# A change to a kernel

A Trainium2 kernel in raw Bass. Each change is traced through the code before it is run; then its result is given, and at the end why.

## The inputs

From the reference program:

~~~python
D_MODEL = 1024
BATCH = 1
SEQ = 256
DEPTH = 2
A_HEADS = 8
A_HEAD_DIM = 64
A_LATENT = 128
IDX_HEADS = 8
IDX_DIM = 32
TOPK_MAX = 256
Q_BLOCK = 128
R_HEADS = 4
R_DK = 128
R_DV = 128
R_CHUNK = 128
CONV_WIDTH = 31
P_HEADS = 8
P_NKEYS = 128
P_EXPERTS = P_NKEYS * P_NKEYS
P_QDIM = 256
P_TOPK = 16
P_TOKEN_BLOCK = 128
EPS = 1e-6
IN_SIZES = (A_HEADS * A_HEAD_DIM,
            A_LATENT,
            IDX_HEADS * IDX_DIM,
            IDX_DIM,
            IDX_HEADS,
            R_HEADS * R_DK,
            R_HEADS * R_DK,
            R_HEADS * R_DV,
            R_HEADS * R_DV)
W_IN_COLS = sum(IN_SIZES)
MIX_WIDTH = A_HEADS * A_HEAD_DIM + R_HEADS * R_DV
kernel_name = 'hybrid_dsa_retention_conformer_peer'
_drawn_inputs = setup_inputs
def setup_inputs(seed: int = 0) -> dict:
    key = jax.random.key(seed)
    ks = iter(jax.random.split(key, 32))
    n_even = (DEPTH + 1) // 2
    n_odd = DEPTH // 2
    D = D_MODEL
    def nrm(shape, scale):
        return jax.random.normal(next(ks), shape, jnp.float32) * scale
    def gain(shape):
        return 1.0 + nrm(shape, 0.01)
    return {
        'x': nrm((BATCH, SEQ, D), 1.0),
        'mix_norm_e': gain((n_even, D)),
        'w_in': nrm((n_even, D, W_IN_COLS), D ** -0.5),
        'kv_norm': gain((n_even, A_LATENT)),
        'w_uk': nrm((n_even, A_HEADS, A_LATENT, A_HEAD_DIM), A_HEAD_DIM ** -0.5),
        'w_uv': nrm((n_even, A_HEADS, A_LATENT, A_HEAD_DIM), A_LATENT ** -0.5),
        'w_o': nrm((n_even, MIX_WIDTH, D), MIX_WIDTH ** -0.5),
        'mix_norm_o': gain((n_odd, D)),
        'conv_w1': nrm((n_odd, D, 2 * D), D ** -0.5),
        'conv_b1': nrm((n_odd, 2 * D), 0.01),
        'conv_dw': nrm((n_odd, CONV_WIDTH, D), CONV_WIDTH ** -0.5),
        'conv_dw_b': nrm((n_odd, D), 0.01),
        'conv_ln_g': gain((n_odd, D)),
        'conv_ln_b': nrm((n_odd, D), 0.01),
        'conv_w2': nrm((n_odd, D, D), D ** -0.5),
        'conv_b2': nrm((n_odd, D), 0.01),
        'ffn_norm': gain((DEPTH, D)),
        'peer_wq': nrm((DEPTH, D, P_HEADS * P_QDIM), D ** -0.5),
        'peer_keys': nrm((DEPTH, 2, P_NKEYS, P_QDIM // 2), (P_QDIM // 2) ** -0.5),
        'peer_u': nrm((DEPTH, P_EXPERTS, D), D ** -0.5),
        'peer_v': nrm((DEPTH, P_EXPERTS, D), D ** -0.5),
        'final_norm': gain((D,)),
    }
def setup_inputs(seed=0):
    import zlib
    import numpy as np
    out = dict(_drawn_inputs(seed))
    spreads = {}
    factors = {'kv_norm': 8.0,
     'mix_norm_o': 8.0,
     'conv_b1': 8.0,
     'conv_dw_b': 5.412,
     'conv_ln_g': 8.0,
     'conv_ln_b': 8.0,
     'conv_b2': 7.175,
     'ffn_norm': 8.0,
     'peer_wq': 3.087,
     'peer_keys': 3.084,
     'peer_u': 3.387,
     'peer_v': 3.053,
     'final_norm': 5.512}
    for name, (base, spread) in spreads.items():
        noise = np.random.default_rng([zlib.crc32(name.encode()), seed]).standard_normal(out[name].shape)
        drawn = base * np.exp(spread * noise) if base else spread * noise
        out[name] = __import__('jax').numpy.asarray(drawn.astype(out[name].dtype))
    for name, factor in factors.items():
        out[name] = (out[name] * factor).astype(out[name].dtype)
    return out
~~~

## The kernel

This version passes the check below. Parts that the changes do not touch are left out, as marked.

~~~python
import concourse.bass as bass
from concourse import mybir
from contextlib import ExitStack
import numpy as np
P = 128
D = 1024
KD = D // P
TILES = 2
SEQ = TILES * P
LAYERS = 2
A_HEADS, A_DIM, LATENT = 8, 64, 128
I_HEADS, I_DIM = 8, 32
TOPK = SEQ // 4
R_HEADS, R_D = 4, 128
# ... lines 15 to 19 left out
C_QA = 0
C_CKV = C_QA + A_HEADS * A_DIM
C_QI = C_CKV + LATENT
C_KI = C_QI + I_HEADS * I_DIM
C_WI = C_KI + I_DIM
C_RQ = C_WI + I_HEADS
C_RK = C_RQ + R_HEADS * R_D
C_RV = C_RK + R_HEADS * R_D
C_RG = C_RV + R_HEADS * R_D
C_END = C_RG + R_HEADS * R_D
W_PARTS = [(C_CKV, C_RQ), (C_QA, C_CKV), (C_RQ, C_RK), (C_RK, C_RV), (C_RV, C_RG), (C_RG, C_END)]
RING = 16
AHEAD = 5
BATCH = 4
# ... lines 34 to 40 stand in the diff
LOWEST = -3e38
NORMS = [(0, 0), (0, 1), (1, 0), (1, 1), (2, 0), (3, 0), (2, 1), (3, 1), (4, 0), (4, 1)]
# ... lines 43 to 49 left out
CP_DW, CP_BA, CP_BG, CP_DWB, CP_G, CP_B = 0, KD * TAPS, KD * TAPS + KD, KD * TAPS + 2 * KD, KD * TAPS + 3 * KD, KD * TAPS + 4 * KD
CP = CP_B + KD
def hybrid_decoder_trunk_kernel(nc, x, gains, w_in, kv_norm, uk_t, uv_w, w_o, rot, decay,
# ... lines 53 to 63 left out
    with ctx:
        def sb(name, shape, dt=f32):
            return ctx.enter_context(nc.sbuf_tensor(name, shape, dt))
        def sem(name):
            return ctx.enter_context(nc.semaphore(name))
        ring = sb("ring", [P, RING, 2 * D])
        x_tok = sb("x_tok", [P, TILES, D])
        h_tok = sb("h_tok", [P, TILES, D])
        h_t = sb("h_t", [P, KD, P])
        gain = sb("gain", [P, 2, D])
        wbuf = sb("wbuf", [P, WBUF, KD, WCOLS])
        conv_buf = sb("conv_buf", [P, KD * (HIST + P) + KD * P])
# ... lines 76 to 109 left out
        ring_flat = ring[:, :, :].rearrange("p r c -> p (r c)")
        at = [0]
        def in_ring(*dims):
            n = int(np.prod(dims))
            v = ring_flat[:, at[0]:at[0] + n]
            at[0] += n
            names = "abcd"[:len(dims)]
            sizes = {names[i]: dims[i] for i in range(len(dims) - 1)}
            return v if len(dims) == 1 else v.rearrange(f"p ({' '.join(names)}) -> p {' '.join(names)}", **sizes)
        w_part = [in_ring(KD, b - a) for a, b in W_PARTS]
        w_end = at[0]
        at[0] = 0
# ... lines 122 to 142 stand in the diff
        rg = in_ring(TILES, R_HEADS * R_D)
        ukt_sb = in_ring(4, LATENT)
        uvw_sb = in_ring(A_HEADS * A_DIM)
        c_tok = in_ring(TILES, LATENT)
        c_t = in_ring(SEQ)
        wi = in_ring(TILES, I_HEADS)
        rot_sb = in_ring(2, SEQ)
        score = in_ring(TILES, SEQ)
# ... lines 151 to 156 stand in the diff
        kvg = in_diag[:, 2 * SEQ:2 * SEQ + LATENT]
        ckv_raw = in_diag[:, 3 * SEQ:3 * SEQ + TILES * LATENT].rearrange("p (t c) -> p t c", t=TILES)
# ... lines 159 to 170 left out
        side = ctx.enter_context(nc.psum_tensor("side", [P, 4, 512], f32))
        side_flat = side[:, :, :].rearrange("p b c -> p (b c)")
# ... lines 173 to 176 left out
        pm = ctx.enter_context(nc.psum_tensor("pm", [P, 4 * 512], f32))
        x_loaded = [sem(f"x_loaded{t}") for t in range(TILES)]
        w_in_loaded = [sem(f"w_in_loaded{i}") for i in range(len(W_PARTS))]
        rot_loaded, uk_loaded, small_loaded, decay_loaded = sem("rot_loaded"), sem("uk_loaded"), sem("small_loaded"), sem("decay_loaded")
        const_ready = sem("const_ready")
        gain_loaded = [sem(f"gain_loaded{i}") for i in range(2)]
        norm_root, h_ready, h_t_ps, h_t_ready = sem("norm_root"), sem("h_ready"), sem("h_t_ps"), sem("h_t_ready")
        x_ready = sem("x_ready")
        bias_added = sem("bias_added")
        proj_ps = sem("proj_ps")
        proj_read = [sem(f"proj_read{b}") for b in range(4)]
        ckv_root, c_ready, c_t_ps, c_t_ready = sem("ckv_root"), sem("c_ready"), sem("c_t_ps"), sem("c_t_ready")
# ... lines 189 to 194 stand in the diff
        ql_ps, ql_ready = sem("ql_ps"), sem("ql_ready")
        logit_ps, logit_ready, expo_ready, prob_ready = sem("logit_ps"), sem("logit_ready"), sem("attn_exp"), sem("prob_ready")
        p_t_ps, p_t_ready, o_ps, o_ready, a_ps, a_ready = (sem(n) for n in ("p_t_ps", "p_t_ready", "o_ps", "o_ready", "a_ps", "a_ready"))
        wo_ps, wo_read = sem("wo_ps"), sem("wo_read")
        w_loaded = [sem(f"w_loaded{i}") for i in range(WBUF)]
        q_ps, q_t_ready, s_ps, s_read, topk_on = sem("q_ps"), sem("q_t_ready"), sem("s_ps"), sem("s_read"), sem("topk_on")
        lead_ready, gate_exp, picks_ready = sem("lead_ready"), sem("gate_exp"), sem("picks_ready")
        gathered = [sem(f"gathered{r}") for r in range(RING)]
        idx_copied, may_gather = sem("idx_copied"), sem("may_gather")
        dots_ready, act_ready, diag_ready, v_added, v_multiplied = (sem(n) for n in ("dots_ready", "act_ready", "diag_ready", "v_added", "v_multiplied"))
        acc_closed = sem("acc_closed")
        pw_ps, sig_ready, glu_ready = sem("pw_ps"), sem("sig_ready"), sem("glu_ready")
        conv_steps, mu_ps, yc_ready, ysq_ready, var_ps, root_ready, u_ready, zsig_ready, z_ready = (
            sem(n) for n in ("conv_steps", "mu_ps", "yc_ready", "ysq_ready", "var_ps", "root_ready", "u_ready", "zsig_ready", "z_ready"))
# ... lines 209 to 222 stand in the diff
        def head_slot(h):
            return (h % 2) * 2 + h // 2
        PROJ = [("ckv", 0, 0), ("ckv", 1, 0), ("qi", 0, 0), ("ki", 0, 0), ("qi", 1, 0), ("ki", 1, 0), ("qa", 0, 1), ("c_t", 0, 0),
                ("rq", 0, 2), ("rk", 0, 3), ("rv", 0, 4), ("rg", 0, 5),
                ("qa", 1, 1), ("rq", 1, 2), ("rk", 1, 3), ("rv", 1, 4), ("rg", 1, 5)]
        def job_of(kind, i=0):
            return next(n for n, (k, j, _) in enumerate(PROJ) if (k, j) == (kind, i))
        @block.sync
        def _(sp):
            for t in range(TILES):
                sp.dma_start(x_tok[:, t, :], x[t * P:(t + 1) * P, :]).then_inc(x_loaded[t], 16)
            sp.dma_start(gain[:, 0, :], gains[0:1, :].broadcast_to([P, D])).then_inc(gain_loaded[0], 16)
            sp.dma_start(gain[:, 1, :], gains[0:1, :].broadcast_to([P, D])).then_inc(gain_loaded[1], 16)
            for i, (a, b) in enumerate(W_PARTS):
                sp.dma_start(w_part[i], w_in_v[:, :, a:b]).then_inc(w_in_loaded[i], 16)
                if i == 0:
                    sp.dma_start(kvg, kv_norm.broadcast_to([P, LATENT])).then_inc(uk_loaded, 16)
                    sp.dma_start(ukt_sb, uk_t).then_inc(uk_loaded, 16)
                    sp.dma_start(uvw_sb, uv_w).then_inc(uk_loaded, 16)
                    sp.dma_start(rot_sb, rot).then_inc(rot_loaded, 16)
                    sp.dma_start(decay_sb[0], decay[:, :, 0:P]).then_inc(decay_loaded, 16)
            sp.dma_start(keys_sb[:, :, :, :], keys_t).then_inc(small_loaded, 16)
            sp.dma_start(chan_sb[:, :], chan).then_inc(small_loaded, 16)
            def load_gain(kind, e):
                g = GAIN_LOADS.index((kind, e))
                user, of = GAIN_LOADS[g - 2]
                sp.wait_ge(h_ready if user == "norm" else bias_added, of + 1)
                row = gains[NORMS[e][0]:NORMS[e][0] + 1, :] if kind == "norm" else b2
                sp.dma_start(gain[:, g % 2, :], row.broadcast_to([P, D])).then_inc(gain_loaded[g % 2], 16)
            def multiplied(n):
# ... lines 253 to 260 left out
                for t, first in enumerate(W_CONV):
                    if first <= n < first + KD:
                        return pw_ps, t * KD + n - first + 1
                    if first + KD <= n < first + KD + 4:
                        return w2_ps, t * 4 + n - first - KD + 1
            def load_chunks(view, first, end, start=0):
                for c in range(start, end):
                    n = first + c
                    if n >= WBUF:
                        sp.wait_ge(*multiplied(n - WBUF))
                    else:
                        sp.wait_ge(ret_s_ready, 1)
                    sp.dma_start(wbuf[:, n % WBUF, :, :], view[:, :, c * WCOLS:(c + 1) * WCOLS]) \
                      .then_inc(w_loaded[n % WBUF], 16)
            load_gain("norm", 2)
            load_gain("norm", 3)
            load_chunks(w_o_v, W_O[0], 2)
            sp.wait_ge(proj_ps, job_of("qa", 1) + 1)
            sp.dma_start(decay_sb[1], decay).then_inc(decay_loaded, 16)
            load_chunks(w_o_v, W_O[0], 4, 2)
            load_chunks(wq_v[0], W_PHASE[0], 6)
            load_chunks(w_o_v, W_O[1], 4)
            load_chunks(wq_v[0], W_PHASE[0] + 4, P_HEADS, 6)
# ... lines 284 to 286 left out
            load_chunks(w1_v, W_CONV[0], KD)
            load_gain("norm", 5)
            load_chunks(w2_v, W_CONV[0] + KD, 4)
# ... lines 290 to 300 left out
            for t in range(TILES):
                sp.wait_ge(h_ready, FIN + t + 1)
                sp.dma_start(out[t * P:(t + 1) * P, :], h_tok[:, t, :]).then_inc(stored, 16)
            sp.wait_ge(stored, 16 * TILES)
        @block.gpsimd
        def _(pool):
            pool.memset(ident[:, :], 1.0)
            pool.memset(zeros[:, :], 0.0)
            pool.memset(mean_w[:, :], 1.0 / D)
            pool.memset(eps[:, :], EPS)
            pool.iota(iota16[:, :], [[1, P_TOP]], base=0, channel_multiplier=0,
                      allow_small_or_imprecise_dtypes=True).then_inc(const_ready, 1)
# ... lines 313 to 318 stand in the diff
                    pool.wait_ge(ready, t + 1)
                    pool.affine_select(out=src[:, t, 0:s], in_=src[:, t, 0:s], compare_op=ALU.is_ge, fill=fill,
                                       base=P * t, pattern=[[-1, s]], channel_multiplier=1).then_inc(done, 1)
            def gathers(p):
                layer, t = p // 2, p % 2
                rounds = PICKS // RING
                with pool.Fori(0, rounds // 2) as i:
                    for half in range(2):
# ... lines 327 to 333 left out
                        for r in range(RING):
                            freed = r0 * RING + r + 1
# ... lines 336 to 342 stand in the diff
                                pool.wait_ge(gathered[r - AHEAD + RING], i * 32 + 16 * r0)
                            pool.sem_inc(may_gather, 1)
# ... lines 345 to 350 stand in the diff
        def _(act):
            def norm(e):
# ... lines 353 to 357 left out
                act.activation(h_tok[:, t, :], x_tok[:, t, :], ACT.Square, accum_out=ss[:, e:e + 1])
                act.drain()
                act.activation(root[:, e:e + 1], ss[:, e:e + 1], ACT.Sqrt, bias=eps[:, :], scale=1.0 / D).then_inc(norm_root, 1)
            def keep_h_t(e, dst):
                act.wait_ge(h_t_ps, e + 1)
                act.copy(dst, norm_at(e).rearrange("p (k c) -> p k c", k=KD)).then_inc(h_t_ready, 1)
# ... lines 364 to 368 left out
            def read(kind, t):
                n = job_of(kind, t)
                act.wait_ge(proj_ps, n + 1)
# ... lines 372 to 374 left out
            def keep_latents(t):
                ps, done = read("ckv", t)
                act.copy(ckv_raw[:, t, :], ps[:, 0:LATENT])
                act.mul(wi[:, t, :].rearrange("p (a b) -> p a b", a=4),
                        ps[:, LATENT:LATENT + I_HEADS].rearrange("p (b a) -> p a b", a=4), I_HEADS ** -0.5).then_inc(done, 1)
# ... lines 380 to 382 left out
                act.activation(c_root[:, t:t + 1], c_ss[:, t:t + 1], ACT.Sqrt, bias=eps[:, :], scale=1.0 / LATENT).then_inc(ckv_root, 1)
            def keep_index(t):
                ps, done = read("qi", t)
                act.copy(qi_t[:, :, columns(t)], ps[:, 0:2 * P].rearrange("p (k c) -> p k c", k=2)).then_inc(done, 1)
                ps, done = read("ki", t)
                act.copy(ki_t[:, columns(t)], ps[:, 0:P]).then_inc(done, 1)
            def relu_index(t):
                s = P * (t + 1)
                act.wait_ge(idx_ps, t + 1)
                act.activation(rel[t].rearrange("p (a c) -> p a c", a=4), side[:, :, 0:2 * s], ACT.Relu).then_inc(rel_ready, 1)
            def keep_qa(t):
                ps, done = read("qa", t)
                act.copy(qa_t[:, :, columns(t)], ps[:, :].rearrange("p (k c) -> p k c", k=4)).then_inc(done, 1)
            def keep_rv(t):
                ps, done = read("rv", t)
                act.copy(rv[:, t, :], ps[:, :]).then_inc(done, 1)
            def gate_of_retention(t):
                n = job_of("rg", t)
                act.wait_ge(proj_ps, n + 1)
                act.activation(rg[:, t, :], pm[:, (n % 4) * 512:(n % 4) * 512 + 512], ACT.Sigmoid).then_inc(rg_sig, 1)
            def root_of_group_norm(t):
                g = slice(t * R_HEADS, (t + 1) * R_HEADS)
                act.wait_ge(gn_var, t + 1)
                act.activation(gn_root[:, g], gn_mv[:, g, 1:2].rearrange("p g s -> p (g s)"), ACT.Sqrt, bias=eps[:, :]).then_inc(gn_rooted, 1)
            def keep_retained(t):
                act.wait_ge(b_t_ps, t + 1)
                act.copy(mix_t[t][:, 4:8, :], b_t_at[t].rearrange("p (k c) -> p k c", k=4)).then_inc(b_t_ready, 1)
            def keep_absorbed(t):
                act.wait_ge(ql_ps, t + 1)
                act.copy(ql_t[t].rearrange("p (b c) -> p b c", b=2), absorbed_ps[t]).then_inc(ql_ready, 1)
            def exp_logits(t):
                act.wait_ge(logit_ready, t + 1)
                act.activation(logit[t], logit[t], ACT.Exp).then_inc(expo_ready, 1)
# ... lines 416 to 424 stand in the diff
            keep_latents(1)
# ... lines 426 to 428 left out
            keep_qa(0)
# ... lines 430 to 449 stand in the diff
                u = p * P_HEADS + b
# ... lines 451 to 481 left out
            def gate_of_glu(t, n):
                c = n % 4
                act.wait_ge(pw_ps, t * KD + n + 1)
                act.wait_ge(glu_ready, t * KD + n + 1)
                act.activation(gate_sig[:, c, :], pm[:, c * 512 + P:c * 512 + 2 * P], ACT.Sigmoid,
                               bias=chan_sb[:, CP_BG + n:CP_BG + n + 1]).then_inc(sig_ready, 1)
            def conv_norm(t):
# ... lines 489 to 491 left out
                act.activation(rstd_y[:, :], pm[:, P:2 * P], ACT.Sqrt, bias=eps[:, :]).then_inc(root_ready, 1)
                act.wait_ge(u_ready, t + 1)
# ... lines 494 to 504 stand in the diff
            expert_round(0, 0)
# ... lines 506 to 540 left out
        def _(dve):
# ... lines 542 to 562 left out
            def rotary(t, j):
                n = job_of(("rq", "rk")[j], t)
                dve.wait_ge(proj_ps, n + 1)
                dve.wait_ge(rot_loaded, 16)
                ps = pm[:, (n % 4) * 512:(n % 4) * 512 + 512].rearrange("p (i a c) -> p i a c", i=2, a=2)
                tok = slice(t * P, (t + 1) * P)
                cos, sin = (rot_sb[:, w, tok].unsqueeze(1).broadcast_to([P, 2, P]) for w in range(2))
                for a in range(2):
                    dve.tensor_tensor(rot_cos[:, a, :, :], ps[:, :, a, :], cos, ALU.mult)
                    last = dve.tensor_tensor(rot_sin[:, a, :, :], ps[:, :, 1 - a, :], sin, ALU.mult)
                last.then_inc(proj_read[n % 4], 1)
                dve.drain()
                dve.tensor_tensor(rqk[:, j, :, 0, tok], rot_cos[:, 0, :, :], rot_sin[:, 0, :, :], ALU.subtract)
                dve.tensor_tensor(rqk[:, j, :, 1, tok], rot_cos[:, 1, :, :], rot_sin[:, 1, :, :], ALU.add).then_inc(rot_ready, 1)
                dve.drain()
            def swish_of_retention(t):
                n = job_of("rg", t)
                dve.wait_ge(rg_sig, t + 1)
                dve.tensor_tensor(rg[:, t, :], pm[:, (n % 4) * 512:(n % 4) * 512 + 512], rg[:, t, :], ALU.mult) \
                    .then_inc(proj_read[n % 4], 1)
# ... lines 583 to 590 left out
            def take_top(t):
                s = P * (t + 1)
                dve.wait_ge(causal_ready, t + 1)
                for _ in range(TOPK // 8):
                    dve.max(best8, score[:, t, 0:s])
                    dve.drain()
                    dve.match_replace(score[:, t, 0:s], best8, score[:, t, 0:s], TAKEN)
                    dve.drain()
                dve.tensor_scalar(mask[:, t, 0:s], score[:, t, 0:s], TAKEN, OFF, ALU.not_equal, ALU.mult).then_inc(taken_ready, 1)
            def decay_scores(t):
                dve.wait_ge(ret_s_ps, t + 1)
                dve.wait_ge(decay_loaded, 16 * (t + 1))
                w = P * (t + 1)
                dve.tensor_tensor(s_t[t].rearrange("p (b h) c -> p b h c", b=2),
                                  retention_ps[t][:, :, 0:2 * w].rearrange("p b (h c) -> p b h c", h=2),
                                  decay_sb[t].rearrange("p (b h) c -> p b h c", b=2), ALU.mult).then_inc(ret_s_ready, 1)
            def group_norm(t):
                ps = retained_ps[t]
                of_tile = slice(t * R_HEADS, (t + 1) * R_HEADS)
                dve.wait_ge(ret_ps, t + 1)
                for h in range(R_HEADS):
                    dve.bn_stats(gn_stat[:, t * R_HEADS + h, :], ps[:, h * R_D:(h + 1) * R_D])
                dve.drain()
                for h in range(R_HEADS):
                    last = dve.bn_aggr(gn_mv[:, t * R_HEADS + h, :], gn_stat[:, t * R_HEADS + h, :])
                last.then_inc(gn_var, 1)
                dve.wait_ge(gn_rooted, t + 1)
                dve.reciprocal(gn_rstd[:, of_tile], gn_root[:, of_tile])
                dve.drain()
                for h in range(R_HEADS):
                    g = t * R_HEADS + h
                    dve.tensor_scalar(b_tok[t][:, h * R_D:(h + 1) * R_D], ps[:, h * R_D:(h + 1) * R_D],
                                      gn_mv[:, g, 0:1], gn_rstd[:, g:g + 1], ALU.subtract, ALU.mult)
                dve.drain()
                dve.tensor_tensor(b_tok[t], b_tok[t], rg[:, t, :], ALU.mult).then_inc(b_ready, 1)
            def logits(t):
                s = P * (t + 1)
                lg = logit[t].rearrange("p (h s) -> p h s", h=A_HEADS)
                dve.wait_ge(logit_ps, t + 1)
                dve.wait_ge(mask_ready, t + 1)
                dve.scalar_tensor_tensor(out=lg, in0=logits_at[t].rearrange("p (h s) -> p h s", h=A_HEADS),
                                         scalar=A_DIM ** -0.5, in1=mask[:, t, 0:s].unsqueeze(1).broadcast_to([P, A_HEADS, s]),
                                         op0=ALU.mult, op1=ALU.add)
                dve.drain()
                dve.tensor_reduce(row_max, lg, AX.X, ALU.max)
                dve.drain()
                dve.tensor_tensor(lg, lg, row_max.unsqueeze(2).broadcast_to([P, A_HEADS, s]), ALU.subtract).then_inc(logit_ready, 1)
            def probs(t):
                s = P * (t + 1)
                lg = logit[t].rearrange("p (h s) -> p h s", h=A_HEADS)
                dve.wait_ge(expo_ready, t + 1)
                dve.tensor_reduce(row_sum, lg, AX.X, ALU.add)
                dve.drain()
                dve.reciprocal(row_inv, row_sum)
                dve.drain()
                dve.tensor_tensor(lg, lg, row_inv.unsqueeze(2).broadcast_to([P, A_HEADS, s]), ALU.mult).then_inc(prob_ready, 1)
                dve.drain()
# ... lines 648 to 652 left out
                    dve.drain().then_inc(x_ready, 1)
            index_scores(0)
# ... lines 655 to 673 stand in the diff
                t, pair = p % 2, range(2)
                both = [(b, j) for b in pair for j in range(2)]
                side = {(b, j): ps_s[:, b, j * P:(j + 1) * P] for b, j in both}
                flat = [cand[:, b, :, :].rearrange("p a b -> p (a b)") for b in pair]
                for b in pair:
                    dve.wait_ge(s_ps, i * 2 + (p * P_HEADS + b + 1))
                    dve.sem_inc(topk_on, 1)
                    for j in range(2):
                        dve.max(top_v[:, b, j, 0:8], side[b, j])
# ... lines 683 to 759 left out
            def close_sum(p):
                dve.wait_ge(acc_closed, p + 1)
                dve.tensor_copy(x_tok[:, p % 2, HALF:D], acc).then_inc(x_ready, 1)
# ... lines 763 to 769 left out
            def conv_quad(t, q):
                tiles = range(4 * q, 4 * q + 4)
                for c in tiles:
                    dve.wait_ge(sig_ready, t * KD + c + 1)
# ... lines 774 to 776 left out
                for w in range(TAPS):
                    for c in tiles:
                        src, dst = glu[:, c, w:w + P], y_t[:, c, :]
                        tap = chan_sb[:, CP_DW + c * TAPS + w:CP_DW + c * TAPS + w + 1]
                        if w == 0:
                            dve.wait_ge(glu_ready, 4 + t * KD + c + 1)
# ... lines 783 to 802 left out
            def conv_out(t):
# ... lines 804 to 807 left out
                for c in range(4):
                    n = 4 * t + c
                    dve.wait_ge(w2_ps, n + 1)
                    xs = x_tok[:, t, c * WCOLS:(c + 1) * WCOLS]
                    dve.tensor_tensor(xs, xs, pm[:, c * 512:c * 512 + WCOLS], ALU.add)
# ... lines 813 to 821 stand in the diff
                add_projected(1, c)
            heads(0, 2)
# ... lines 824 to 857 left out
        def _(pe):
# ... lines 859 to 864 left out
            def product(dst, lhs, rhs):
                for k in range(KD):
                    last = pe.matmul(dst, lhs(k), rhs(k), start=(k == 0), stop=(k == KD - 1))
                return last
# ... lines 869 to 873 left out
            def project(kind, t):
                n = job_of(kind, t)
                part = PROJ[n][2]
                pe.wait_ge(w_in_loaded[part], 16)
                if n >= 4:
                    pe.wait_ge(proj_read[n % 4], n // 4)
                ps, w, h = pm[:, (n % 4) * 512:(n % 4) * 512 + 512], w_part[part], h_in[t]
                if kind == "ckv":
                    product(ps[:, 0:LATENT], lambda k: h[:, k, :], lambda k: w[:, k, 0:LATENT])
                    c0 = C_WI - C_CKV
                    last = product(ps[:, LATENT:LATENT + I_HEADS], lambda k: h[:, k, :], lambda k: w[:, k, c0:c0 + I_HEADS])
                elif kind == "qi":
                    c0 = C_QI - C_CKV
# ... lines 887 to 895 stand in the diff
                elif kind in ("rq", "rk"):
                    for i in range(2):
                        for a in range(2):
                            c0 = i * 2 * R_D + a
                            last = product(ps[:, (2 * i + a) * P:(2 * i + a + 1) * P], lambda k: w[:, k, c0:c0 + 2 * R_D - 1:2],
                                           lambda k: h[:, k, :])
                else:
                    last = product(ps[:, :], lambda k: h[:, k, :], lambda k: w[:, k, :])
                last.then_inc(proj_ps, 1)
            def transpose_latents():
                n = job_of("c_t", 0)
                pe.wait_ge(proj_read[n % 4], n // 4)
# ... lines 908 to 910 left out
                last.then_inc(proj_ps, 1)
            def index_products(t):
                s = P * (t + 1)
                pe.wait_ge(proj_read[job_of("qi", t) % 4], job_of("qi", t) // 4 + 1)
                pe.wait_ge(proj_read[job_of("ki", t) % 4], job_of("ki", t) // 4 + 1)
                if t:
                    pe.wait_ge(rel_ready, t)
                for h in range(I_HEADS):
                    rows = slice((h % 4) * I_DIM, (h % 4 + 1) * I_DIM)
                    c0 = (h // 4) * s
# ... lines 921 to 927 stand in the diff
                        rows = slice(b * 64, b * 64 + 64)
                        for n, s in enumerate((t, 0)[:t + 1]):
                            c0 = (h // 2) * P * (t + 1) + n * P
                            for a in range(2):
                                last = pe.matmul(retention_ps[t][:, b, c0:c0 + P],
                                                 rqk[rows, 1, h // 2, a, s * P:(s + 1) * P], rqk[rows, 0, h // 2, a, t * P:(t + 1) * P],
                                                 start=(a == 0), stop=(a == 1))
                last.then_inc(ret_s_ps, 1)
            def retain(t):
# ... lines 937 to 942 stand in the diff
                    last = pe.matmul(dst, s_t[t][:, head_slot(h), 0:P], rv[:, t, v], start=True, stop=(t == 0))
                    if t:
                        last = pe.matmul(dst, s_t[t][:, head_slot(h), P:2 * P], rv[:, 0, v], start=False, stop=True)
                last.then_inc(ret_ps, 1)
            def transpose_retained(t):
                pe.wait_ge(b_ready, t + 1)
                for h in range(R_HEADS):
                    last = pe.transpose(b_t_at[t][:, h * P:(h + 1) * P], b_tok[t][:, h * R_D:(h + 1) * R_D], ident[:, :])
# ... lines 951 to 957 stand in the diff
                    rows = slice((h % 2) * A_DIM, (h % 2 + 1) * A_DIM)
                    last = pe.matmul(absorbed_ps[t][:, h % 2, (h // 2) * P:(h // 2 + 1) * P], ukt_sb[rows, h // 2, :],
                                     qa_t[rows, h // 2, t * P:(t + 1) * P], start=True, stop=True)
                last.then_inc(ql_ps, 1)
            def logit_products(t):
                s = P * (t + 1)
# ... lines 964 to 970 stand in the diff
                last.then_inc(logit_ps, 1)
# ... lines 972 to 990 stand in the diff
                last.then_inc(a_ps, 1)
            def chunk(n):
                pe.wait_ge(w_loaded[n % WBUF], 16 * (n // WBUF + 1))
# ... lines 994 to 999 stand in the diff
                project(kind, t)
            index_products(0)
# ... lines 1002 to 1032 stand in the diff
                await_h_t((2, 3, 5, 7)[p])
                if p == 0:
# ... lines 1035 to 1071 left out
            def close_sum(p):
                pe.matmul(acc, zeros[:, :], x_tok[:, p % 2, HALF:D], start=False, stop=True).then_inc(acc_closed, 1)
            def conv_in(t, c):
                w = chunk(W_CONV[t] + c)
                pe.wait_ge(glu_ready, t * KD + c + 1)
# ... lines 1077 to 1080 left out
            def conv_mean(t):
                pe.wait_ge(conv_steps, (t + 1) * KD * TAPS)
                product(pm[:, 0:P], lambda k: mean_w[:, :], lambda k: y_t[:, k, :]).then_inc(mu_ps, 1)
            def conv_variance(t):
                pe.wait_ge(ysq_ready, t + 1)
                product(pm[:, P:2 * P], lambda k: mean_w[:, :], lambda k: z_t[:, k, :]).then_inc(var_ps, 1)
            def conv_out(t, c):
                pe.wait_ge(z_ready, t + 1)
                w = chunk(W_CONV[t] + KD + c)
                dst = pm[:, c * 512:c * 512 + WCOLS]
                product(dst, lambda k: z_t[:, k, :], lambda k: w[:, k, :]).then_inc(w2_ps, 1)
            norm_h_t(2)
# ... lines 1093 to 1099 stand in the diff
            expert_round(0, 0, lambda b: output_product(1, b))
            heads(0, 3)
# ... lines 1102 to 1176 left out
~~~

## The check

Each version is built for the chip and then run in the instruction-level simulator with its race detector on. The run must end, and the outputs must be finite and agree with the reference within bounds. A version can fail by a data race, a semaphore race, a deadlock, NaN or inf, wrong values, a read of memory that it has not written, or a refusal by the build. The simulator fills memory that was never written with NaN and refuses most reads of bytes that still belong to an earlier tile.

## Change 1, to the kernel above

~~~diff
--- before.py
+++ after.py
@@ -34,7 +34,7 @@
 HALF = D // 2
 WCOLS = 256
 WBUF = 2
-FIRST_FREE = 8
+FIRST_FREE = 7
 MASKED = -(2.0 ** 126)
 TAKEN = -(2.0 ** 127)
 OFF = -1e30
@@ -122,21 +122,22 @@
         rel = [in_ring(I_HEADS * P * (t + 1)) for t in range(TILES)]
         at[0] = 0
         logit, p_t, o_t = [in_ring(A_HEADS * P)], [in_ring(1, A_HEADS * P)], [in_ring(A_HEADS * P)]
+        at[0] = 0
+        p_t.append(in_ring(2, A_HEADS * P))
+        o_t.append(in_ring(A_HEADS * P))
         assert at[0] <= KD * (C_RQ - C_CKV)
         decay_sb = [wbuf[:, 0, :, :].rearrange("p k c -> p (k c)")[:, 0:R_HEADS * P].rearrange("p (h c) -> p h c", h=R_HEADS)]
         at[0] = KD * (C_RQ - C_CKV)
         decay_sb.append(in_ring(R_HEADS, 2 * P))
-        at[0] = FIRST_FREE * 2 * D
         ql_t = [h_tok[:, 0, :], in_ring(A_HEADS * P)]
-        s_t = [h_tok[:, 1, 0:R_HEADS * P].rearrange("p (h c) -> p h c", h=R_HEADS), in_ring(R_HEADS, 2 * P)]
-        b_tok = [h_tok[:, 1, R_HEADS * P:2 * R_HEADS * P], in_ring(R_HEADS * R_D)]
         logit.append(in_ring(A_HEADS * SEQ))
-        p_t.append(in_ring(2, A_HEADS * P))
-        o_t.append(ql_t[1])
-        assert at[0] <= w_end
+        assert at[0] <= KD * (C_RQ - C_CKV + C_CKV)
+        assert w_end - 2 * KD * R_HEADS * R_D >= FIRST_FREE * 2 * D
         at[0] = w_end
         qa_t = in_ring(4, SEQ)
         qi_t = in_ring(2, SEQ)
+        s_t = [h_tok[:, 1, 0:R_HEADS * P].rearrange("p (h c) -> p h c", h=R_HEADS), qa_t]
+        b_tok = [h_tok[:, 1, R_HEADS * P:2 * R_HEADS * P], qi_t.rearrange("p a c -> p (a c)")]
         ki_t = in_ring(SEQ)
         rqk = in_ring(2, 2, 2, SEQ)
         rv = in_ring(TILES, R_HEADS * R_D)
@@ -151,6 +152,7 @@
         assert at[0] <= RING * 2 * D, at[0]
         h_in = [conv_buf[:, t * D:(t + 1) * D].rearrange("p (k c) -> p k c", k=KD) for t in range(TILES)]
         mix_t = h_in
+        ki_w = h_t
         in_diag = diag[:, :, :].rearrange("p k c -> p (k c)")
         rot_cos = onehot[:, 0, :, :, :].rearrange("p a b c -> p (a b c)").rearrange("p (a i c) -> p a i c", a=2, i=2)
         rot_sin = in_diag[:, 0:2 * SEQ].rearrange("p (a i c) -> p a i c", a=2, i=2)
@@ -189,6 +191,7 @@
         idx_ps, rel_ready, score_ready, causal_ready = sem("idx_ps"), sem("rel_ready"), sem("score_ready"), sem("causal_ready")
         taken_ready, mask_ready = sem("taken_ready"), sem("mask_ready")
         rot_ready = sem("rot_ready")
+        ki_copied = sem("ki_copied")
         rg_sig = sem("rg_sig")
         ret_s_ps, ret_s_ready, ret_ps = sem("ret_s_ps"), sem("ret_s_ready"), sem("ret_ps")
         gn_var, gn_rooted, b_ready, b_t_ps, b_t_ready = sem("gn_var"), sem("gn_rooted"), sem("b_ready"), sem("b_t_ps"), sem("b_t_ready")
@@ -209,14 +212,14 @@
         w2_ps = sem("w2_ps")
         stored = sem("stored")
         block = ctx.enter_context(nc.Block())
-        retention_ps = [side[:, 0:2, :], pm[:, 0:1024].rearrange("p (b c) -> p b c", b=2)]
-        retained_ps = [side_flat[:, 1024:1536], pm[:, 0:512]]
-        b_t_at = [side_flat[:, 1536:2048], pm[:, 512:1024]]
+        retention_ps = [side[:, 0:2, :], pm[:, 512:1536].rearrange("p (b c) -> p b c", b=2)]
+        retained_ps = [side_flat[:, 1024:1536], pm[:, 1536:2048]]
+        b_t_at = [side_flat[:, 0:512], pm[:, 0:512]]
         absorbed_ps = [side[:, 0:2, :], pm[:, 1024:2048].rearrange("p (b c) -> p b c", b=2)]
         logits_at = [side_flat[:, 0:A_HEADS * P], pm[:, 0:A_HEADS * SEQ]]
         p_t_at = [side_flat[:, 1024:2048], pm[:, :]]
-        o_at = [side_flat[:, 0:1024], pm[:, 0:1024]]
-        a_at = [side_flat[:, 1024:1536], pm[:, 1024:1536]]
+        o_at = [side_flat[:, 0:1024], pm[:, 512:1536]]
+        a_at = [side_flat[:, 1536:2048], pm[:, 1536:2048]]
         wo_at = [[side_flat[:, c * 512:c * 512 + WCOLS] for c in range(4)], [pm[:, c * 512:c * 512 + WCOLS] for c in range(4)]]
         def norm_at(e):
             return side_flat[:, 1024:2048] if e == 2 else pm[:, 1024:2048] if e == 1 else pm[:, 0:1024]
@@ -313,6 +316,12 @@
             pool.wait_ge(const_ready, 1)
             pool.affine_select(out=ident[:, :], in_=ident[:, :], compare_op=ALU.is_equal, fill=0.0, base=0,
                                pattern=[[-1, P]], channel_multiplier=1).then_inc(const_ready, 1)
+            c0 = C_KI - C_CKV
+            pool.wait_ge(w_in_loaded[0], 16)
+            for k in range(KD):
+                last = pool.tensor_copy(ki_w[:, k, :].rearrange("p (g c) -> p g c", g=4),
+                                        w_part[0][:, k, c0:c0 + I_DIM].unsqueeze(1).broadcast_to([P, 4, I_DIM]))
+            last.then_inc(ki_copied, 1)
             for t in range(TILES):
                 s = P * (t + 1)
                 for src, ready, fill, done in ((score, score_ready, MASKED, causal_ready), (mask, taken_ready, OFF, mask_ready)):
@@ -336,7 +345,7 @@
                             pool.wait_ge(v_added, i * (2 * RING) + freed)
                             pool.wait_ge(v_multiplied, i * (2 * RING) + freed)
                             if p == 0 and half == 0 and r == FIRST_FREE:
-                                pool.wait_ge(a_ready, 2)
+                                pool.wait_ge(b_t_ready, 2)
                             if r >= AHEAD:
                                 pool.wait_ge(gathered[r - AHEAD], i * 32 + 16 * (r0 + 1))
                             elif p or half:
@@ -345,6 +354,7 @@
                             pool.indirect_dma_start(ring[:, r, :], None, table[layer],
                                                     bass.IndirectOffsetOnAxis(idx_now[:, half, r:r + 1], 0)) \
                                 .then_inc(gathered[r], 16)
+            pool.wait_ge(a_ready, 2)
             for p in range(2 * LAYERS):
                 gathers(p)
         @block.scalar
@@ -416,9 +426,10 @@
             def keep_probs(t):
                 act.wait_ge(p_t_ps, t + 1)
                 act.copy(p_t[t], p_t_at[t].rearrange("p (s c) -> p s c", s=t + 1)).then_inc(p_t_ready, 1)
-            def keep_attended(t):
+            def keep_latent_sums(t):
                 act.wait_ge(o_ps, t + 1)
                 act.copy(o_t[t], o_at[t]).then_inc(o_ready, 1)
+            def keep_attended(t):
                 act.wait_ge(a_ps, t + 1)
                 act.copy(mix_t[t][:, 0:4, :], a_at[t].rearrange("p (k c) -> p k c", k=4)).then_inc(a_ready, 1)
             keep_latents(0)
@@ -430,20 +441,18 @@
             ps, done = read("c_t", 0)
             act.copy(c_t, ps[:, 0:SEQ]).then_inc(done, 1)
             relu_index(1)
+            keep_absorbed(0)
+            exp_logits(0)
             keep_rv(0)
             gate_of_retention(0)
+            keep_probs(0)
             keep_qa(1)
+            keep_latent_sums(0)
             root_of_group_norm(0)
-            keep_absorbed(0)
+            keep_attended(0)
             keep_retained(0)
-            exp_logits(0)
-            keep_rv(1)
-            gate_of_retention(1)
-            keep_probs(0)
-            keep_attended(0)
             keep_absorbed(1)
-            root_of_group_norm(1)
-            keep_retained(1)
+            exp_logits(1)
             def keep_input(e):
                 keep_h_t(e, h_t[:, :, :])
             def keep_query(p, i, b):
@@ -494,11 +503,15 @@
                 act.activation(z_t[:, :, :], y_t[:, :, :], ACT.Sigmoid).then_inc(zsig_ready, 1)
             norm(2)
             keep_input(2)
-            exp_logits(1)
             keep_queries(0, 0)
             keep_probs(1)
+            keep_rv(1)
+            keep_latent_sums(1)
             keep_attended(1)
             gate_exps(0, 0)
+            gate_of_retention(1)
+            root_of_group_norm(1)
+            keep_retained(1)
             keep_queries(0, 1)
             gate_exps(0, 1)
             keep_queries(0, 2)
@@ -655,19 +668,16 @@
             take_top(0)
             index_scores(1)
             rotary(0, 0)
+            take_top(1)
             rotary(0, 1)
-            take_top(1)
+            logits(0)
+            probs(0)
             swish_of_retention(0)
             decay_scores(0)
             group_norm(0)
             rotary(1, 0)
-            rotary(1, 1)
-            logits(0)
-            probs(0)
-            swish_of_retention(1)
-            decay_scores(1)
             add_projected(0, 0)
-            group_norm(1)
+            logits(1)
             for c in range(1, 4):
                 add_projected(0, c)
             def heads(p, i):
@@ -813,9 +823,12 @@
                 dve.drain().then_inc(x_ready, 1)
             dve.wait_ge(const_ready, 2)
             norm(2)
-            logits(1)
             probs(1)
+            rotary(1, 1)
             heads(0, 0)
+            decay_scores(1)
+            swish_of_retention(1)
+            group_norm(1)
             heads(0, 1)
             expert_round(0, 0)
             for c in range(4):
@@ -887,9 +900,8 @@
                     for i in range(2):
                         last = product(ps[:, i * P:(i + 1) * P], lambda k: w[:, k, c0 + i * P:c0 + (i + 1) * P], lambda k: h[:, k, :])
                 elif kind == "ki":
-                    c0 = C_KI - C_CKV
-                    for g in range(4):
-                        last = product(ps[g * I_DIM:(g + 1) * I_DIM, 0:P], lambda k: w[:, k, c0:c0 + I_DIM], lambda k: h[:, k, :])
+                    pe.wait_ge(ki_copied, 1)
+                    last = product(ps[:, 0:P], lambda k: ki_w[:, k, :], lambda k: h[:, k, :])
                 elif kind == "qa":
                     for i in range(4):
                         last = product(ps[:, i * P:(i + 1) * P], lambda k: w[:, k, i * P:(i + 1) * P], lambda k: h[:, k, :])
@@ -921,7 +933,6 @@
                     last = pe.matmul(side[:, h % 4, c0:c0 + s], qi_t[rows, h // 4, t * P:(t + 1) * P], ki_t[rows, 0:s], start=True, stop=True)
                 last.then_inc(idx_ps, 1)
             def retention_scores(t):
-                pe.wait_ge(rel_ready, 2)
                 pe.wait_ge(rot_ready, 2 * (t + 1))
                 for b in range(2):
                     for h in (b, b + 2):
@@ -937,6 +948,8 @@
                 pe.wait_ge(ret_s_ready, t + 1)
                 n = job_of("rv", t)
                 pe.wait_ge(proj_read[n % 4], n // 4 + 1)
+                if t:
+                    pe.wait_ge(a_ready, t + 1)
                 for h in range(R_HEADS):
                     dst = retained_ps[t][:, h * R_D:(h + 1) * R_D]
                     v = slice(h * R_D, (h + 1) * R_D)
@@ -951,7 +964,11 @@
                 last.then_inc(b_t_ps, 1)
             def absorb(t):
                 pe.wait_ge(uk_loaded, 48)
-                pe.wait_ge(ret_s_ready, t + 1)
+                if t:
+                    for b in (2, 3):
+                        pe.wait_ge(proj_read[b], 3)
+                else:
+                    pe.wait_ge(rel_ready, 2)
                 n = job_of("qa", t)
                 pe.wait_ge(proj_read[n % 4], n // 4 + 1)
                 for h in range(A_HEADS):
@@ -964,7 +981,9 @@
                 n = job_of("c_t", 0)
                 pe.wait_ge(proj_read[n % 4], n // 4 + 1)
                 pe.wait_ge(ql_ready, t + 1)
-                pe.wait_ge(b_t_ready, t + 1)
+                if t:
+                    for b in (0, 1):
+                        pe.wait_ge(proj_read[b], 4)
                 for h in range(A_HEADS):
                     q0 = (h % 2) * 4 * P + (h // 2) * P
                     last = pe.matmul(logits_at[t][:, h * s:(h + 1) * s], ql_t[t][:, q0:q0 + P], c_t[:, 0:s], start=True, stop=True)
@@ -972,19 +991,25 @@
             def transpose_probs(t):
                 s = P * (t + 1)
                 pe.wait_ge(prob_ready, t + 1)
+                if t:
+                    pe.wait_ge(rot_ready, 4)
                 for k in range(t + 1):
                     for h in range(A_HEADS):
                         c0 = (k * A_HEADS + h) * P
                         last = pe.transpose(p_t_at[t][:, c0:c0 + P], logit[t][:, h * s + k * P:h * s + (k + 1) * P], ident[:, :])
                 last.then_inc(p_t_ps, 1)
-            def attend(t):
+            def latent_sums(t):
                 pe.wait_ge(p_t_ready, t + 1)
                 for half in range(2):
                     for k in range(t + 1):
                         last = pe.matmul(o_at[t][:, half * 512:(half + 1) * 512], c_tok[:, k, :], p_t[t][:, k, half * 512:(half + 1) * 512],
                                          start=(k == 0), stop=(k == t))
                 last.then_inc(o_ps, 1)
+            def attended_values(t):
                 pe.wait_ge(o_ready, t + 1)
+                if t:
+                    n = job_of("rv", t)
+                    pe.wait_ge(proj_read[n % 4], n // 4 + 1)
                 for h in range(A_HEADS):
                     last = pe.matmul(a_at[t][(h % 2) * A_DIM:(h % 2 + 1) * A_DIM, (h // 2) * P:(h // 2 + 1) * P],
                                      uvw_sb[:, h * A_DIM:(h + 1) * A_DIM], o_t[t][:, h * P:(h + 1) * P], start=True, stop=True)
@@ -994,6 +1019,7 @@
                 return wbuf[:, n % WBUF, :, :]
             def output_product(t, c):
                 pe.wait_ge(a_ready, t + 1)
+                pe.wait_ge(b_t_ready, t + 1)
                 w = chunk(W_O[t] + c)
                 product(wo_at[t][c], lambda k: mix_t[t][:, k, :], lambda k: w[:, k, :]).then_inc(wo_ps, 1)
             for kind, t in (("ckv", 0), ("ckv", 1), ("qi", 0), ("ki", 0), ("qi", 1), ("ki", 1)):
@@ -1002,31 +1028,28 @@
             project("qa", 0)
             transpose_latents()
             index_products(1)
-            for kind in ("rq", "rk", "rv", "rg"):
-                project(kind, 0)
+            project("rq", 0)
+            absorb(0)
+            project("rk", 0)
+            logit_products(0)
+            project("rv", 0)
+            project("rg", 0)
+            transpose_probs(0)
             retention_scores(0)
             project("qa", 1)
+            pe.wait_ge(ret_s_ready, 1)
+            latent_sums(0)
             retain(0)
             project("rq", 1)
-            absorb(0)
-            project("rk", 1)
+            attended_values(0)
             transpose_retained(0)
-            logit_products(0)
-            project("rv", 1)
-            project("rg", 1)
-            transpose_probs(0)
-            attend(0)
-            for b in range(4):
-                pe.wait_ge(proj_read[b], sum(1 for n in range(len(PROJ)) if n % 4 == b))
-            retention_scores(1)
             absorb(1)
             output_product(0, 0)
-            retain(1)
-            output_product(0, 1)
-            output_product(0, 2)
-            transpose_retained(1)
-            output_product(0, 3)
             logit_products(1)
+            for c in range(1, 4):
+                output_product(0, c)
+            pe.wait_ge(logit_ready, 2)
+            project("rk", 1)
             def await_h_t(e):
                 pe.wait_ge(h_t_ready, e + 1)
             def heads_start(p):
@@ -1093,7 +1116,14 @@
             heads_start(0)
             heads(0, 0)
             transpose_probs(1)
-            attend(1)
+            pe.wait_ge(p_t_ready, 2)
+            project("rv", 1)
+            latent_sums(1)
+            attended_values(1)
+            retention_scores(1)
+            project("rg", 1)
+            retain(1)
+            transpose_retained(1)
             open_sum(0)
             heads(0, 1)
             heads(0, 2)
~~~

### Trace

1. Inventory, in diff order.
 - FIRST_FREE goes from 8 to 7.
 - The ring carve is redone: `p_t[1]`, `o_t[1]`, `ql_t[1]`, `logit[1]` move, `s_t[1]` takes `qa_t`, `b_tok[1]` takes `qi_t`.
 - `ki_w = h_t` and semaphore `ki_copied` are new.
 - The `pm` and `side` views for retention, retained, b_t, o and a move.
 - Pool copies the replicated ki weights, waits `a_ready` 2 before all gathers and `b_t_ready` 2 at r == 7.
 - ACT splits `keep_attended` and reorders. DVE moves tile 1's retention after `heads(0, 0)`.
 - PE uses `ki_w`, changes waits in absorb, logits, transposes, retain and output_product, splits `attend`, and moves rk, rv and rg of tile 1 later.

2. Ring offsets in floats; a slot is 2048. C_CKV = 512, C_RQ = 936, so part 0 is 0..3392, qa 3392..7488, rq 7488..11584, rk 11584..15680, rv 15680..19776, rg 19776..23872 = `w_end`. The second carve gives logit[0] 0..1024, p_t[0] 1024..2048, o_t[0] 2048..3072; p_t[1] 0..2048 and o_t[1] 2048..3072; decay_sb[1] 3392..4416, ql_t[1] 4416..5440, logit[1] 5440..7488. The asserts hold: 3072 <= 3392, 7488 <= 7488, 15680 >= 14336.

3. Do the shared pairs collide? p_t[1] is copied after `p_t_ps` 2, which follows `latent_sums(0)` on PE; PE had waited `o_ready` 1 and finished the tile 0 transposes by then. `s_t[1]` needs [P, 4, 256], which is `qa_t`'s shape; it is written after `ret_s_ps` 2, later than `absorb(1)`. `b_tok[1]` is 512 wide and `qi_t` is 2*256. These fit.

4. The ki copy: Pool waits `w_in_loaded[0]` 16, reads SBUF and writes SBUF, legal for GpSimd. PE waits `ki_copied` 1. ACT overwrites `h_t` first in `keep_input(2)`, behind `h_t_ps` 3, after the ki products. `rel` overwrites part 0 only after `idx_ps`. The access closes on `pe.wait_ge(ki_copied, 1)`.

5. Can tile 0's new order deadlock? Jobs keep their numbers: rq0 8, rk0 9, rv0 10, rg0 11, qa1 12, rq1 13, rk1 14, rv1 15, rg1 16. `absorb(0)` waits `rel_ready` 2, then side banks 0,1 pass to logits by `ql_ready` 1. `transpose_probs(0)` waits `prob_ready` 1, which needs rotary(0,0) and rotary(0,1); rq0 and rk0 are already issued. `retention_scores(0)` reuses side 0,1 after `prob_ready`. `latent_sums(0)` sits behind `pe.wait_ge(ret_s_ready, 1)`. retain(0) uses side bank 2 after `p_t_ready` 1, attended values bank 3, b_t bank 0 after `o_ready` 1. ACT's order (probs, qa1, latent sums, root, attended, retained) agrees with it. No cycle appears.

6. Tile 1 banks. `absorb(1)` uses pm banks 2,3 with `proj_read[2]`, `[3]` at 3: jobs 2,6,10 and 3,7,11. `logit_products(1)` adds banks 0,1 at 4: jobs 0,4,8,12 and 1,5,9,13. Project rk1 goes to bank 2 after `logit_ready` 2; `transpose_probs(1)` waits `rot_ready` 4. rv1 is in bank 3 after `p_t_ready` 2, latent sums in banks 1,2, attended in bank 3 after `proj_read[3]` 4. rg1 in bank 0 needs `proj_read[0]` 4, met already. retain(1) in bank 3 waits `a_ready` 2. The banks are ordered.

7. What do the moved projections read? `project` uses `h_in[t]` as h, and `mix_t = h_in`, so `mix_t[1]` is conv_buf[:, 1024:2048], the bytes of `h_in[1]`. On PE the tail is:
 - `attended_values(1)`, whose last matmul increments `a_ps` to 2
 - `retention_scores(1)`
 - `project("rg", 1)`, reading `h[:, k, :]` for k = 0..7 of `h_in[1]`
 On ACT, `keep_attended(1)` does `act.wait_ge(a_ps, t + 1)` and then `act.copy(mix_t[t][:, 0:4, :], ...)`, overwriting k = 0..3.

8. Does any wait stand between them? `project("rg", 1)` waits `w_in_loaded[5]` and `proj_read[0]` >= 4. `retention_scores(1)` waits `rot_ready` 4. None follows this copy, and ACT's copy waits for nothing from job 16. PE engine order cannot hold ACT back: the engines run independently. The removed order had `project("rg", 1)` before `attend`, and its loop waited for every `proj_read`; both are gone. So the write of h_in[1] chunks 0..3 races with the reads of job 16. If the copy lands first, rg of tile 1 is computed from attended values, finite but wrong.

9. Is the other half covered? `keep_retained(1)` writes `mix_t[1][:, 4:8, :]` after `b_t_ps` 2, later than job 16 on PE. Only chunks 0..3 are exposed. Tile 0 is safe, as rg0 is issued before `attended_values(0)`.

10. A second place: decay_sb[1] (3392..4416) lies in slots 1 and 2, below FIRST_FREE. `decay_scores(1)` now reads it after `heads(0, 0)`. Gathers into slots 1 and 2 wait `a_ready` 2, not `b_t_ready` 2. Their wait on picks is in left-out lines (327 to 333), as is the first release of `v_added`, so this stays a probable second race and the verdict does not lean on it.

11. Weighing. No refusal by the build or deadlock was found in the printed lines. The unordered pair in step 8 exists on every schedule and is fully printed: the ACT write of `mix_t[1][:, 0:4, :]` against the PE read of `h_in[1]` in `project("rg", 1)`. Wrong values would only be its consequence. The forecast is that the race detector reports this conflict first.

Verdict before the run: it fails with a data race (chance of passing: 3 in 100).

### Result

The version failed with a data race.

~~~text
RaceCondition: Single-core race (core 0)
READ(conv_buf) without proper synchronization with prior op WRITE(conv_buf) which is Activation instruction #43, but this READ is only synchronized with Activation instructions through #42.
Prior Instruction I-1637 : ACT TensorCopy wait:S[a_ps]>=2 out=[dt.float32@conv_buf_set+1024:[[2288, 128], [1, 512]]] in=[dt.float32@pm_set+1536:[[2048, 128], [1, 512]]]  update:S[a_ready]++1
Current Instruction I-7284 :  PE Matmult wait:S[proj_read0]>=4 out=[dt.float32@pm_set:[[2048, 128], [1, 512]]] in=[dt.float32@ring_set+19776:[[32768, 128], [1, 512]], dt.float32@conv_buf_set+1024:[[2288, 128], [1, 128]]] start_tensor_calc=True stop_tensor_calc=False tile_size=(128, 128) tile_position=(0, 0) 
~~~

## Trying a fix

Step 8 found this fault. The PE read at `conv_buf` +1024, with weights at `ring` +19776 and wait `proj_read0` >= 4, is job 16; ACT #43 is `keep_attended(1)`. Job 16 must precede `attended_values(1)`. Step 10's likely decay race is mended too, with `ret_s_ready` 2.

~~~diff
--- before.py
+++ after.py
@@ -356,4 +356,5 @@
                                 .then_inc(gathered[r], 16)
             pool.wait_ge(a_ready, 2)
+            pool.wait_ge(ret_s_ready, 2)
             for p in range(2 * LAYERS):
                 gathers(p)
@@ -1119,8 +1120,8 @@
             pe.wait_ge(p_t_ready, 2)
             project("rv", 1)
+            project("rg", 1)
             latent_sums(1)
             attended_values(1)
             retention_scores(1)
-            project("rg", 1)
             retain(1)
             transpose_retained(1)
~~~

`a_ps` 2 now follows job 16's reads, so `keep_attended(1)` cannot overtake them. Bank 0 is free after `p_t_ready` 2, job order stays rv 15, rg 16, and bank 0 stays untouched until `transpose_retained(1)`. The Pool wait protects `decay_sb[1]`; `decay_scores(1)` needs no gather, so no cycle appears. Left-out bank users and gather waits remain the risk, but the printed orderings close. Chance of passing: 83 in 100.

The patched version passed the check.

The pass confirms that the reported pair is ordered; the patched version was not run on a chip. Moving job 16 cures that fault. "Job 16 must precede `attended_values(1)`" is too strong: `keep_attended(1)` could wait for `proj_ps` 17 instead. The Pool wait guards a race guessed partly from left-out lines, was not tested alone, and holds back even slot 0, which `decay_sb[1]` does not touch.

## Why change 1 failed

A read on one engine needs a semaphore path that orders it against a conflicting write on another. The Trainium skill's architecture overview says that engines run in parallel and that unsynced access is a real hazard. Before the change, `project("rg", 1)` preceded `attend(1)` on PE. On a chip, `retention_scores(1)` gave ACT time to copy first, so the gate could come from attended values (not run).

The trace in hindsight. The forecast was right. Steps 7 and 8 decided it, giving the pair, the bytes and the missing wait. Step 10 rested partly on left-out pick and release lines, and no result settles it: `decay_sb[1]` at 3392..4416 does touch slots 1 and 2, and the patched version adds `ret_s_ready` 2 before all gathers, so its pass does not show whether the race was there. The pass agrees with the tile 0 order and the bank handoffs of steps 5 and 6; the patched version only moves job 16 earlier, into bank 0, after `p_t_ready` 2.

To carry over. When a projection is moved later on PE, list every buffer that aliases its input operand and check that each write that must come after the moved read still waits, directly or through other waits, on that read or on a matmul, transpose or drain that PE issues after it, as the wait on `a_ps` no longer did for `mix_t[1]` over `h_in[1]`.
